# A change to a kernel

A Trainium2 kernel in Tile for eight cores. Each change is traced through the code before it is run; then its result is given, and at the end why.

## The inputs

From the reference program:

~~~python
D_MODEL = 1024
BATCH = 1
SEQ = 1024
DEPTH = 1
GRID_W = 64
CTX_LEN = 256
EPS = 1e-6
HY_WIDTH = D_MODEL // 2
HY_ORDER = 2
SHORT_CONV = 3
FILT_BANDS = 8
FILT_EMB = 1 + 2 * FILT_BANDS
FILT_HIDDEN = 64
DECAY_TARGET = 1e-2
FAST_DECAY_PCT = 0.3
SLOW_DECAY_PCT = 1.5
NA_HEADS = 8
NA_HEAD_DIM = 64
NA_WIDTH = NA_HEADS * NA_HEAD_DIM
NA_WIN_H = 8
NA_WIN_W = 16
NA_COL_BLOCK = 16
NA_COL_BAND = 32
N_EXPERTS = 16
EC_CAPACITY = 2
D_FF_EXPERT = 2816
COL_Q = 3 * HY_WIDTH
COL_K = COL_Q + NA_WIDTH
COL_V = COL_K + NA_WIDTH
COL_G_HY = COL_V + NA_WIDTH
COL_G_NA = COL_G_HY + D_MODEL
P_IN = COL_G_NA + D_MODEL
kernel_name = 'hybrid_hyena_natten_ec_dit_block'
~~~

The reference program's inputs, by name, type and shape, before any split over the cores:

~~~text
x: bfloat16 [1, 1024, 1024]
c: bfloat16 [1, 1024]
ctx: bfloat16 [1, 256, 1024]
c_ctx: bfloat16 [1024]
w_mod: bfloat16 [1, 1024, 6144]
b_mod: bfloat16 [1, 6144]
norm1_g: bfloat16 [1, 1024]
norm2_g: bfloat16 [1, 1024]
w_in: bfloat16 [1, 1024, 5120]
b_in: bfloat16 [1, 5120]
hy_short_w: bfloat16 [1, 3, 1536]
hy_short_b: bfloat16 [1, 1536]
hy_skip: bfloat16 [1, 2, 512]
filt_w1: bfloat16 [1, 17, 64]
filt_b1: bfloat16 [1, 64]
filt_w2: bfloat16 [1, 64, 64]
filt_b2: bfloat16 [1, 64]
filt_w3: bfloat16 [1, 64, 2048]
filt_freq: bfloat16 [1, 64]
na_rpb: bfloat16 [1, 8, 15, 31]
w_branch_hy: bfloat16 [1, 512, 1024]
w_branch_na: bfloat16 [1, 512, 1024]
w_out: bfloat16 [1, 1024, 1024]
w_router: bfloat16 [1, 1024, 16]
w_gate: bfloat16 [1, 16, 1024, 2816]
w_up: bfloat16 [1, 16, 1024, 2816]
w_down: bfloat16 [1, 16, 2816, 1024]
final_g: bfloat16 [1024]
~~~

## The kernel

This version passes the check below. Parts that the changes do not touch are left out, as marked.

~~~python
import math
from contextlib import ExitStack
import numpy as np
import ml_dtypes
import concourse.bass as bass
import concourse.tile as tile
from concourse import mybir
from concourse.kernels.custom_comms.mesh import (
    tile_mesh_allgather_device,
    tile_mesh_alltoall_device,
)
F32 = mybir.dt.float32
BF = mybir.dt.bfloat16
ACT = mybir.ActivationFunctionType
OP = mybir.AluOpType
AX = mybir.AxisListType
GROUPS = [list(range(8))]
L8 = ("core_a", "core_b", "hbm")
EPS = 1e-6
NEG = -1.0e30
def dbg(tc, name, ap):
    pass
def input_shard_spec():
    return {
        "w_mod": (None, None, L8),
        "b_mod": (None, L8),
        "hy_skip": (None, None, L8),
        "na_rpb": (None, L8, None, None),
        "w_gate": (None, L8, None, None),
        "w_up": (None, L8, None, None),
        "w_down": (None, L8, None, None),
    }
def _dft_tables():
# ... lines 34 to 37 left out
    for k1 in (2, 6, 4, None, 1, 3, 7, 5):
        if k1 is None:
            k = np.concatenate([16 * np.arange(64), 8 + 16 * np.arange(64)])
        else:
            k = k1 + 16 * r
        ang = 2 * np.pi * np.outer(r, k) / 2048.0
        c, s = np.cos(ang), np.sin(ang)
        if k1 is None:
            s[:, 0] = alt
            fw += [c, s]
            ci, si = sc * np.cos(ang).T.copy(), sc * np.sin(ang).T.copy()
            ci[0] = 0.5 * sc
            si[0] = 0.5 * sc * alt
            co, so = ci.copy(), si.copy()
            co[64:] *= -1
            so[64:] *= -1
            iv += [ci, si, co, so]
        else:
            fw += [c, s]
            iv += [sc * c.T, sc * s.T]
    a = np.concatenate([np.stack(fw, 1), np.stack(iv, 1)], 1)
    return np.ascontiguousarray(a.astype(np.float32))
def _ivm(s):
    return 16 + 2 * s + (2 if s > 3 else 0)
def _feats():
    L = 1024
    pos = np.arange(L, dtype=np.float64)
    t = pos / (L - 1)
    om = 2.0 * math.pi * pos / L
    bands = np.linspace(1e-4, 7, 8)
    ang = om[:, None] * bands[None]
    return np.concatenate([t[:, None], np.cos(ang), -np.sin(ang)], -1).T.astype(np.float32).copy()
def _deltas():
    mx = math.log(1e-2) / 0.3
    mn = math.log(1e-2) / 1.5
    d = -np.abs(np.linspace(mn, mx, 512)) / 1023.0
    return np.tile(d.reshape(8, 1, 64), (1, 128, 1)).astype(np.float32)
def _nat_consts():
    bf = ml_dtypes.bfloat16
    G = np.zeros((31, 127), np.float32)
    for ci in range(31):
        for m in range(127):
            if ci + m == 78:
                G[ci, m] = 1
    mask = np.zeros((128, 64), np.float32)
    for p in range(128):
        c = p % 64
        ws = min(max(c - 8, 0), 48)
        for kc in range(64):
            if not (ws <= kc < ws + 16):
                mask[p, kc] = NEG
    tri = np.triu(np.ones((128, 128), np.float32), 1)
    return G.astype(bf), mask.astype(bf), tri
def kernel(tc, ins, outs):
    nc = tc.nc
    out = outs[0]
    x, ctx = ins["x"], ins["ctx"]
    R2 = math.sqrt(0.5)
    C8, S8 = math.cos(math.pi / 8), math.sin(math.pi / 8)
    dft_d = nc.inline_tensor(_dft_tables(), name="dft_tab")
    feat_d = nc.inline_tensor(_feats(), name="feat_tab")
    delt_d = nc.inline_tensor(_deltas(), name="delta_tab")
    G_np, mask_np, tri_np = _nat_consts()
    g_d = nc.inline_tensor(G_np, name="g_tab")
    mask_d = nc.inline_tensor(mask_np, name="mask_tab")
    tri_d = nc.inline_tensor(tri_np, name="tri_tab")
    id32_d = nc.inline_tensor(np.eye(128, dtype=np.float32), name="id32_tab")
    id16_d = nc.inline_tensor(np.eye(128).astype(ml_dtypes.bfloat16), name="id16_tab")
    iota_d = nc.inline_tensor(np.arange(128, dtype=np.float32)[:, None].copy(), name="iota_tab")
    tpos_d = nc.inline_tensor(
        (np.arange(128)[:, None] + 128 * np.arange(8)[None]).astype(np.float32), name="tpos_tab"
    )
    pid = nc.sync.partition_id()
    pid_v = nc.vector.partition_id()
    es = ExitStack()
    keep = es.enter_context(tc.sbuf_pool(name="keep", bufs=1))
    ps_state = {}
    def psum_phase(bufs):
        if "es" in ps_state:
            ps_state["es"].close()
        ps_state["es"] = ExitStack()
        ps_state["pool"] = ps_state["es"].enter_context(tc.psum_pool(name="psp", bufs=1))
        ps_state["bufs"] = bufs
    PS_WIDE = dict(mm=2, tp=2, na=1)
    PS_CONV = dict(mm=1, tp=1, na=2)
    cvp = es.enter_context(tc.psum_pool(name="cvp", bufs=1))
    psum_phase(PS_WIDE)
    def bank(tag, dt=F32):
        n = 2 if tag == "na" else 1
        pool, bufs = (cvp, 2) if tag == "cv" else (ps_state["pool"], ps_state["bufs"][tag])
        return pool.tile([128, (512 if dt == F32 else 1024) * n], dt, name=tag + "_ps", tag=tag, bufs=bufs)
    wg, wu, wd = ins["w_gate"], ins["w_up"], ins["w_down"]
    chunks, loads = {}, []
    FGS = [(4 * i, min(4, 22 - 4 * i)) for i in range(6)]
# ... lines 132 to 137 left out
    SLOTS = ["A"] * 2 + ["B"] * 8 + ["C"] * 3
    SYNC = mybir.DependencyInfo(mybir.DependencyClass.Sync, mybir.DependencyReason.DATA)
    NOSYNC = mybir.DependencyInfo(mybir.DependencyClass.NoSync, mybir.DependencyReason.DATA)
    def load_next(after=()):
        i = len(loads)
        e, kind, fg = order[i]
        f0, nf = FGS[fg]
        t = wpools[SLOTS[i % 13]].tile([128, 4096], BF, name="wch", tag="wch")
        if kind == "d":
            v = t[:, 0 : 1024 * nf].rearrange("p (f n) -> p f n", f=nf)
            src = wd[0, e, 128 * f0 : 128 * (f0 + nf), :].rearrange("(f p) n -> p f n", p=128)
        else:
            v = t[:, 0 : 1024 * nf].rearrange("p (k n) -> p k n", k=8)
            src = (wg if kind == "g" else wu)[0, e, :, 128 * f0 : 128 * (f0 + nf)].rearrange("(k p) n -> p k n", p=128)
        ins_ = nc.sync.dma_start(out=v, in_=src)
        for a in after:
            tc.add_manual_dep(ins_.ins, a.ins.name, SYNC)
        loads.append(ins_)
        chunks[order[i]] = v
    id32 = keep.tile([128, 128], F32, name="id32")
    id16 = keep.tile([128, 128], BF, name="id16")
    cols = keep.tile([128, 51], F32, name="cols")
    modall = keep.tile([128, 8, 12], F32, name="modall")
    sc = keep.tile([128, 64], F32, name="sc")
    gT = keep.tile([128, 16, 128], F32, name="gT")
    wr = keep.tile([128, 8, 16], BF, name="wr")
    GWt = {}
    GWt["wrs"] = keep.tile([128, 8, 16], F32, name="wrs")
    GWt["lgB"] = keep.tile([128, 16], F32, name="lgB")
    triU = keep.tile([128, 128], F32, name="triU")
    io128 = keep.tile([128, 1], F32, name="io128")
    ones16 = keep.tile([128, 128], BF, name="ones16")
    pC_s, T1_s, T1a_s, E2_s = ExitStack(), ExitStack(), ExitStack(), ExitStack()
    rowsP = es.enter_context(tc.sbuf_pool(name="rowsP", bufs=1, side="right"))
    pC = pC_s.enter_context(tc.sbuf_pool(name="pC", bufs=1, side="right"))
    T1a = T1a_s.enter_context(tc.sbuf_pool(name="T1a", bufs=1, side="right"))
    T1 = T1_s.enter_context(tc.sbuf_pool(name="T1", bufs=1))
    E2b_s = ExitStack()
    E2b = E2b_s.enter_context(tc.sbuf_pool(name="E2b", bufs=1))
    E2 = E2_s.enter_context(tc.sbuf_pool(name="E2", bufs=1))
    xTo = T1.tile([128, 8, 128], BF, name="xTo")
    wloads = []
    N1, N2, FG, BG, BO, SW, SB = 0, 8, 16, 24, 40, 43, 49
    fbv = E2.tile([3, 2, 64], BF, name="fbv")
    for i, nm in enumerate(("filt_b1", "filt_b2", "filt_freq")):
        nc.gpsimd.dma_start(out=fbv[i : i + 1, 0, :], in_=ins[nm][:])
    nc.vector.tensor_copy(fbv[:, 1, :], fbv[:, 0, :])
    gt = pC.tile([31, 127], BF, name="gt")
    nc.gpsimd.dma_start(out=gt[:], in_=g_d[:])
    maskt = pC.tile([128, 64], BF, name="maskt")
    nc.gpsimd.dma_start(out=maskt[:], in_=mask_d[:])
    rpb = pC.tile([15, 31], BF, name="rpb")
    nc.gpsimd.dma_start(out=rpb[:], in_=ins["na_rpb"][0, 0])
    vecA = T1.tile([22, 128], BF, name="vecA")
    vecB = T1.tile([51, 128], BF, name="vecB")
    nc.gpsimd.memset(vecB[:], 0.0)
    rows = lambda t: t.rearrange("(k p) -> k p", p=128)
    drow = E2.tile([128, 64], F32, name="drow")
    nc.sync.dma_start(out=drow[:], in_=delt_d[bass.ds(pid, 1)].rearrange("a p o -> (a p) o"))
    tpos = E2.tile([128, 8], F32, name="tpos")
    nc.scalar.dma_start(out=tpos[:], in_=tpos_d[:])
    nc.scalar.dma_start(out=id16[:], in_=id16_d[:])
    nc.sync.dma_start(out=vecA[0:8, :], in_=rows(ins["c"][0]))
    nc.sync.dma_start(out=vecA[8:16, :], in_=rows(ins["c_ctx"][:]))
    nc.sync.dma_start(out=vecA[16:22, :], in_=rows(ins["b_mod"][0]))
    wmod = T1.tile([128, 8, 768], BF, name="wmod", tag="wm")
    nc.sync.dma_start(out=wmod[:], in_=ins["w_mod"][0].rearrange("(k p) n -> p k n", p=128))
    xt = T1.tile([128, 8, 1024], BF, name="xt", tag="t16")
    for h in range(2):
# ... lines 207 to 210 left out
    featT = E2b.tile([17, 1024], F32, name="featT", tag="fe")
    fw1 = E2.tile([17, 64], BF, name="fw1")
    fw2 = E2.tile([128, 64], BF, name="fw2")
    fw3 = E2.tile([128, 4, 64], BF, name="fw3")
    nc.scalar.dma_start(out=fw1[:], in_=ins["filt_w1"][0])
    for h in range(2):
        nc.scalar.dma_start(out=fw2[64 * h : 64 * h + 64, :], in_=ins["filt_w2"][0])
    nc.scalar.dma_start(out=featT[:], in_=feat_d[:])
    for h in range(2):
        nc.sync.dma_start(
            out=fw3[64 * h : 64 * h + 64],
            in_=ins["filt_w3"][0].rearrange("h (a n) -> h a n", a=4)[:, :, bass.ds(pid * 64, 64)],
        )
    skrow = E2.tile([1, 128], BF, name="skrow")
    nc.scalar.dma_start(out=skrow[:], in_=ins["hy_skip"][0].rearrange("a b -> (a b)").unsqueeze(0))
    nc.scalar.dma_start(out=id32[:], in_=id32_d[:])
    w_in = ins["w_in"]
    wv = w_in[0][:, 0:3072].rearrange("(k p) (a n) -> p k a n", p=128, a=6)
    b_in = ins["b_in"]
    nc.gpsimd.dma_start(out=vecB[N1 : N1 + 8, :], in_=rows(ins["norm1_g"][0]))
    nc.gpsimd.dma_start(out=vecB[N2 : N2 + 8, :], in_=rows(ins["norm2_g"][0]))
    nc.gpsimd.dma_start(out=vecB[FG : FG + 8, :], in_=rows(ins["final_g"][:]))
    nc.gpsimd.dma_start(out=vecB[BG : BG + 16, :], in_=rows(b_in[0, 3072:5120]))
    sw, sb = ins["hy_short_w"], ins["hy_short_b"]
    nc.sync.dma_start(
        out=vecB[BO : BO + 3, :].rearrange("g (a n) -> g a n", a=2),
# ... lines 237 to 245 left out
    wraw = T1a.tile([128, 8, 384], BF, name="wraw")
    for a in range(6):
        ld = nc.sync.dma_start(out=wraw[:, :, 64 * a : 64 * a + 64], in_=wv[:, :, a, bass.ds(pid * 64, 64)])
        wloads.append(ld)
    dfw = pC.tile([128, 16, 128], F32, name="dfw")
    nc.sync.dma_start(out=dfw[:], in_=dft_d[:, 0:16])
    ctxt = T1a.tile([128, 2, 1024], BF, name="ctxt", tag="ctxt")
    nc.sync.dma_start(out=ctxt[:], in_=ctx[0].rearrange("(b p) d -> p b d", p=128))
    nc.gpsimd.dma_start(out=wr[:], in_=ins["w_router"][0].rearrange("(k p) n -> p k n", p=128))
    nc.gpsimd.dma_start(out=triU[:], in_=tri_d[:])
    nc.gpsimd.dma_start(out=io128[:], in_=iota_d[:])
    nc.gpsimd.memset(ones16[:], 1.0)
    with tc.high_priority():
        pv = bank("tp", BF)
        nc.tensor.transpose(pv[:, 0:22], vecA[:], id16[0:22, 0:22])
        colsA = T1.tile([128, 22], F32, name="colsA")
        nc.vector.tensor_copy(colsA[:], pv[:, 0:22])
        csig = T1.tile([128, 16], F32, name="csig")
        nc.scalar.activation(csig[:], colsA[:, 0:16], ACT.Tanh, scale=0.5)
        nc.vector.tensor_scalar(csig[:], csig[:], 0.5, 0.5, OP.mult, OP.add)
        nc.vector.tensor_mul(csig[:], csig[:], colsA[:, 0:16])
        csp = T1.tile([128, 8, 2, 2], BF, name="csp")
        csv = csig[:].rearrange("p (w k) -> p k w", w=2)
        nc.vector.tensor_copy(csp[:, :, :, 0], csv)
        nc.vector.tensor_sub(csp[:, :, :, 1], csv, csp[:, :, :, 0])
        pm = bank("mm")
        for j in range(6):
            for k in range(8):
# ... lines 274 to 277 left out
        modown = T1.tile([128, 6, 2], F32, name="modown")
        modt = T1.tile([128, 6, 2, 2], F32, name="modt")
        nc.vector.tensor_copy(modt[:].rearrange("p a b c -> p (a b c)"), pm[:, 0:24])
        nc.vector.tensor_add(modown[:], modt[:, :, :, 0], modt[:, :, :, 1])
        mo_ = nc.vector.tensor_add(modown[:], modown[:], colsA[:, 16:22].unsqueeze(2).to_broadcast([128, 6, 2]))
    tile_mesh_allgather_device(
        tc, modall[:], modown[:].rearrange("p a b -> p (a b)"), "R p f -> S p R f", replica_groups=GROUPS
    )
    for ld in wloads:
        tc.add_manual_dep(ld.ins, mo_.ins.name, SYNC)
    mod = modall[:].rearrange("p r (a b) -> p (r a) b", b=2)
    def mcol(j, w=0):
        return mod[:, j, w : w + 1]
    dec = E2.tile([128, 8, 64], F32, name="dec")
    for b in range(8):
        nc.scalar.activation(dec[:, b], drow[:], ACT.Exp, scale=tpos[:, b : b + 1])
    fbc = E2.tile([128, 3], F32, name="fbc")
    pfb = bank("tp", BF)
    nc.tensor.transpose(pfb[:, 0:3], fbv[:].rearrange("a h n -> a (h n)"), id16[0:3, 0:3])
    nc.vector.tensor_copy(fbc[:], pfb[:, 0:3])
    fw1f = E2.tile([17, 64], F32, name="fw1f")
    nc.vector.tensor_copy(fw1f[:], fw1[:])
    fw2f = E2.tile([128, 64], F32, name="fw2f")
    nc.gpsimd.tensor_copy(fw2f[:], fw2[:])
    TWO_PI_HI = 6.28125
    TWO_PI_LO = 2 * math.pi - 6.28125
    MAGIC = 12582912.0
    def sin_layer(mms, bcol, name):
        h = E2.tile([128, 512], F32, name=name)
        ps = bank("mm")
        for g, (w, m) in enumerate(mms):
            nc.tensor.matmul(ps[64 * g : 64 * g + 64, :], w, m, start=True, stop=True)
        nc.vector.tensor_scalar(h[:], ps[:], fbc[:, bcol : bcol + 1], fbc[:, 2:3], OP.add, OP.mult)
        kk = E2.tile([128, 512], F32, name="kk", tag="kk")
# ... lines 312 to 320 left out
    xT = T1a.tile([128, 8, 1024], BF, name="xT")
    cT = T1a.tile([128, 8, 256], BF, name="cT")
    ssq = T1.tile([128, 10], F32, name="ssq")
    junk = T1.tile([128, 1024], BF, name="junk", tag="junk")
    def xsrc(b):
        return xt[:, b, :] if b < 8 else ctxt[:, b - 8, :]
    def xpose(b):
        ptt = bank("tp", BF)
        for k in range(8):
            nc.tensor.transpose(ptt[:, 128 * k : 128 * k + 128], xsrc(b)[:, 128 * k : 128 * k + 128], id16[:])
        dst = xT[:, :, 128 * b : 128 * b + 128] if b < 8 else cT[:, :, 128 * (b - 8) : 128 * (b - 8) + 128]
        (nc.vector.tensor_copy if b in (1, 4, 7) else nc.scalar.copy)(dst, ptt[:].rearrange("p (k t) -> p k t", k=8))
    def sumsq(b):
        nc.scalar.activation(junk[:], xsrc(b), ACT.Square, accum_out=ssq[:, b : b + 1])
    for b in range(8):
        xpose(b)
    h2h = E2.tile([128, 512], BF, name="h2h")
    h2l = E2.tile([128, 512], BF, name="h2l")
    nc.scalar.copy(h2h[:], h2f[:])
    nc.vector.tensor_sub(h2l[:], h2f[:], h2h[:])
    FU = E2.tile([128, 2, 8, 128], F32, name="FU")
    FUv = FU[:].rearrange("p a b (o n) -> p a b o n", o=2)
    for q in range(4):
        ps = bank("cv")
# ... lines 345 to 361 left out
    Fs = E2.tile([128, 8, 128], F32, name="Fs")
# ... lines 363 to 371 left out
    shp = T1.tile([128, 8, 2, 2], BF, name="shp")
    nc.vector.tensor_copy(shp[:, :, :, 0], mod[:, 0:8, :])
    nc.vector.tensor_sub(shp[:, :, :, 1], mod[:, 0:8, :], shp[:, :, :, 0])
    Whi = T1a.tile([128, 8, 384], BF, name="Whi")
    Wlo = T1a.tile([128, 8, 384], BF, name="Wlo")
# ... lines 377 to 386 left out
    zbt = T1.tile([128, 3, 2, 2], F32, name="zbt")
    nc.vector.tensor_copy(zbt[:].rearrange("p a b c -> p (a b c)"), pz[:, 0:12])
    zb = pC.tile([128, 3, 2], F32, name="zb")
    nc.vector.tensor_add(zb[:], zbt[:, :, :, 0], zbt[:, :, :, 1])
    nc.vector.tensor_add(zb[:], zb[:], cols[:, BO : BO + 3].unsqueeze(2).to_broadcast([128, 3, 2]))
    nzb = T1.tile([128, 3], F32, name="nzb")
    nc.vector.tensor_scalar(nzb[:], zb[:, :, 0], -1.0, None, OP.mult)
    swc = T1.tile([128, 2], F32, name="swc")
# ... lines 395 to 400 left out
    z3 = T1.tile([128, 3, 1026], F32, name="z3", tag="t16")
    zA, zB, zC = z3[:, 0], z3[:, 1], z3[:, 2]
    QQ = pC.tile([128, 1024], BF, name="QQ")
    KH = pC.tile([128, 1280], BF, name="KH")
    KL = pC.tile([128, 1280], BF, name="KL")
    vT_ = pC.tile([128, 1280], BF, name="vT_")
    uA = T1.tile([128, 1024], F32, name="uA", tag="wm")
    uB = T1.tile([64, 1024], F32, name="uB", tag="uB")
    vT = pC.tile([128, 8, 64], F32, name="vT")
    x1t = pC.tile([128, 8, 64], F32, name="x1t")
    x2t = pC.tile([128, 8, 64], F32, name="x2t")
    rr = T1.tile([128, 10], F32, name="rr")
    hbg = keep.tile([128, 16], F32, name="hbg")
    nc.vector.tensor_scalar(hbg[:], cols[:, BG : BG + 16], 0.5, None, OP.mult)
    rB = T1a.tile([128, 1280], F32, name="rB")
    def proj(g, hf, tag, ps=None):
        po = ps[:, 512 * hf : 512 * hf + 512] if ps is not None else None
        if ps is None:
            ps = bank(tag)
            po = ps[:]
        for i in range(16):
            k = i % 8
            w = (Whi if i < 8 else Wlo)[:, k, 128 * g : 128 * g + 128]
            nc.tensor.matmul(po, w, xT[:, k, 512 * hf : 512 * hf + 512], start=i == 0, stop=i == 15)
        return ps
    def zevac(ps, g, hf):
        o = 1 if g < 2 else 0
        sl = slice(o + 512 * hf, o + 512 * hf + 512)
        z = (zA, zB, zC)[g]
        nc.vector.tensor_mul(z[:, sl], ps, rB[:, 512 * hf : 512 * hf + 512])
    def shortconv(g, z, u, P):
        w0 = SW + 3 * g
        V = nc.vector
        V.tensor_copy(z[:, 0:1], nzb[:, g : g + 1])
        V.tensor_copy(z[:, 1025:1026], nzb[:, g : g + 1])
        nc.scalar.activation(
            u[:], z[0:P, 1:1025], ACT.Identity, bias=swc[0:P, g : g + 1], scale=cols[0:P, w0 + 1 : w0 + 2]
        )
        for d, o in ((0, 0), (2, 2)):
            w = cols[0:P, w0 + d : w0 + d + 1]
            V.scalar_tensor_tensor(u[:], z[0:P, o : o + 1024], w, u[:], OP.mult, OP.add)
    def row_stats(b0, b1, tag="na"):
        r_ = rr[:, b0:b1]
        nc.vector.tensor_scalar(r_, ssq[:, b0:b1], 1.0 / 1024, EPS, OP.mult, OP.add)
# ... lines 445 to 460 left out
    for hf in range(2):
# ... lines 462 to 464 left out
        ps = bank("mm")
# ... lines 466 to 471 left out
    for hf in range(2):
# ... lines 473 to 477 left out
    Wc = T1a.tile([128, 8, 2, 128], BF, name="Wc", tag="ctxt")
    ct_ = T1.tile([128, 256], F32, name="ct_")
    wct = T1.tile([128, 8, 128], F32, name="wct", tag="hxf")
# ... lines 481 to 488 left out
    def stage1_even(U, A, B, A0, A8, tmp):
        V = nc.vector
# ... lines 491 to 506 left out
    def stage1_odd(U, A, B, tmp, t2):
        V = nc.vector
        p2, m2 = tmp[:, 2], tmp[:, 6]
        X = t2[:, 0:4]
# ... lines 511 to 516 left out
        E = t2[:, 8:16]
# ... lines 518 to 529 left out
    KR = pC.tile([128, 8, 2, 128], F32, name="KR")
    KW = pC.tile([128, 8, 128], F32, name="KW")
    ftmp = E2b.tile([128, 12, 128], F32, name="ftmp", tag="ftmp")
    ft2w = E2b.tile([128, 18, 128], F32, name="ft2", tag="ft2")
    ft2 = ft2w[:, 0:16]
    for part, U in ((0, Fs[:]), (1, FU[:, 0])):
        fe = E2b.tile([128, 2, 4, 128], F32, name="fe", tag="fe")
        fo = E2b.tile([128, 2, 4, 128], F32, name="fo", tag="fo")
# ... lines 538 to 570 left out
    zq = T1.tile([128, 1], F32, name="zq")
    kf = T1.tile([128, 1280], F32, name="kf", tag="wm")
# ... lines 573 to 584 left out
    div = E2b.tile([128, 18, 128], F32, name="div", tag="ft2")
# ... lines 586 to 588 left out
    qf = T1.tile([128, 1024], F32, name="qf", tag="uB")
    ql = T1.tile([128, 1024], BF, name="ql", tag="junk")
    bc8 = lambda t: t.unsqueeze(2).to_broadcast([128, 8, 128])
    G = nc.gpsimd
    hxf = T1.tile([128, 8, 128], F32, name="hxf", tag="hxf")
    def f_hxf():
        G.tensor_mul(hxf[:], xTo[:], rBo[:].unsqueeze(1).to_broadcast([128, 8, 128]))
        G.tensor_mul(hxf[:], hxf[:], bc8(sc[:, 0:8]))
        G.tensor_add(hxf[:], hxf[:], bc8(mod[:, 0:8, 0]))
    def f_hx():
        hxh = NAp.tile([128, 8, 128], BF, name="hxh")
        hxl = NAp.tile([128, 8, 128], BF, name="hxl")
        st["hx"] = (hxh, hxl)
        nc.scalar.copy(hxh[:], hxf[:])
        G.tensor_sub(hxl[:], hxf[:], hxh[:])
    def f_x2():
        shortconv(1, zB, uB, 64)
        ps = bank("mm")
        for b in range(8):
            nc.tensor.transpose(ps[:, 64 * b : 64 * b + 64], uB[:, 128 * b : 128 * b + 128], id32[0:64, 0:64])
        nc.scalar.copy(x2t[:], ps[:].rearrange("p (b n) -> p b n", b=8))
    def f_q():
        nc.scalar.activation(qf[hs], zB[hs, 1:1025], ACT.Identity, bias=zq[hs], scale=0.125)
        nc.scalar.copy(QQ[hs], qf[hs])
        nc.gpsimd.tensor_sub(ql[hs], qf[hs], QQ[hs])
        nc.sync.dma_start(out=QQ[lw], in_=ql[hs])
# ... lines 615 to 634 left out
    def f_vtk():
        ps = bank("tp", BF)
        for b in range(10):
            nc.tensor.transpose(
                ps[:, 64 * b : 64 * b + 64], vT_[hs, 128 * b : 128 * b + 128], id16[hs, 64:128]
            )
        nc.vector.tensor_copy(vtk[:], ps[:, 0:512].rearrange("p (b n) -> p b n", b=8))
        nc.vector.tensor_copy(vck[:], ps[:, 512:640].rearrange("p (b n) -> p b n", b=2))
    def f_gw():
# ... lines 644 to 647 left out
        GW = G_s.enter_context(tc.sbuf_pool(name="GW", bufs=1))
        for nm in ("RCh", "RCn"):
            GWt[nm] = GW.tile([128, 8, 128], BF, name=nm)
        for nm in ("WH", "WN", "WO"):
            GWt[nm] = GW.tile([128, 8, 1024], BF, name=nm)
        GWt["mf"] = GW.tile([128, 8, 128], F32, name="mf")
        GWt["mt"] = GW.tile([128, 4, 128], F32, name="mt")
        GWt["mh"] = GW.tile([128, 8, 128], BF, name="mh")
        GWt["ml"] = GW.tile([128, 8, 128], BF, name="ml")
        GWt["xo"] = GW.tile([128, 1024], BF, name="xo")
# ... lines 658 to 664 left out
    def hl_send(src, rc, tg):
        snd = NAp.tile([128, 8, 128], BF, name="snd_" + tg, tag="snd")
        hl = NAp.tile([128, 8, 2, 64], BF, name="hl_" + tg, tag="hl")
        nc.scalar.copy(hl[:, :, 0, :], src[:])
        nc.vector.tensor_sub(hl[:, :, 1, :], src[:], hl[:, :, 0, :])
        pt_ = bank("cv" if tg == "h" else "tp", BF)
        for b in range(8):
            nc.tensor.transpose(pt_[:, 128 * b : 128 * b + 128], hl[:, b].rearrange("p a n -> p (a n)"), id16[:])
        nc.vector.tensor_copy(snd[:], pt_[:].rearrange("p (b t) -> p b t", b=8))
        if tg == "h":
            f_gw()
        tile_mesh_alltoall_device(tc, GWt[rc][:], snd[:], replica_groups=GROUPS)
    def f_merge(W_, rc, q, tag):
        ps = bank(tag)
        for i in range(4):
            j = 4 * q + i
            for R in range(8):
                nc.tensor.matmul(
                    ps[:, 128 * i : 128 * i + 128], GWt[W_][:, R, 128 * j : 128 * j + 128],
                    GWt[rc][:, R], start=R == 0, stop=R == 7,
                )
        return ps[:].rearrange("p (i t) -> p i t", i=4)
    def f_ma(q):
        def f():
            sl = slice(4 * q, 4 * q + 4)
            nc.vector.tensor_mul(GWt["mf"][:, sl], f_merge("WH", "RCh", q, "cv"), gT[:, sl])
        return f
    G_s = ExitStack()
    st = {}
    def f_na_a(b):
        def f():
# ... lines 696 to 712 left out
            mx = NAp.tile([128, 1], F32, name="mx", tag="mx", bufs=2)
            nc.vector.reduce_max(mx[:], pss[:, 0 : nk + 256], AX.X, negate=True)
            Pm = NAp.tile([128, 832], BF, name="Pm", tag="Pm", bufs=2)
            sm = NAp.tile([128, 1], F32, name="sm", tag="sm", bufs=2)
# ... lines 717 to 719 left out
    def f_na_b(b):
        def f():
# ... lines 722 to 733 left out
            PT = NAp.tile([128, 7, 128], BF, name="PT", tag="PT", bufs=2)
# ... lines 735 to 746 left out
    def long_conv(U, o, mulT, Y):
        V = nc.vector
        tmp = T2.tile([128, 12, 64], F32, name="ctmp", tag="ctmp")
        t2 = T2.tile([128, 16, 64], F32, name="ct2", tag="ct2")
        TR = [T2.tile([128, 4, 3, 64], F32, name="TR%d" % g, tag="TR%d" % g) for g in range(2)]
        YT = E2b.tile([128, 2, 4, 3, 64], F32, name="YT", tag="ftmp")
        YT = [YT[:, g] for g in range(2)]
        ZZ = E2b.tile([128, 2, 4, 2, 64], F32, name="ZZ", tag="fo")
        ZZ = [ZZ[:, g] for g in range(2)]
# ... lines 756 to 776 left out
        def pointwise(g, P):
            T = T2.tile([128, 2, 4, 2, 64], F32, name="pwt", tag="pwt")
            V.tensor_mul(T[:, 0], P, KR[:, 4 * g : 4 * g + 4, :, ko])
            V.tensor_mul(T[:, 1], P, KW[:, 4 * g : 4 * g + 4, ko].unsqueeze(2).to_broadcast([128, 4, 2, 64]))
            V.tensor_sub(YT[g][:, :, 0], T[:, 0, :, 0], T[:, 1, :, 1])
            V.tensor_add(YT[g][:, :, 1], T[:, 1, :, 0], T[:, 0, :, 1])
            V.tensor_scalar(YT[g][:, :, 2], YT[g][:, :, 0], -1.0, None, OP.mult)
# ... lines 784 to 810 left out
        cw = T2.tile([128, 16, 64], F32, name="cw", tag="ct2")
        Z0, Z1 = ZZ
        pr = lambda t: t.rearrange("p a n -> p (a n)")
        Sp2, Sm2, Ep, Em = cw[:, 0:2], cw[:, 2:4], cw[:, 4:6], cw[:, 6:8]
        V.tensor_add(Sp2, Z0[:, 0], Z0[:, 1])
# ... lines 816 to 818 left out
        q8 = E2b.tile([128, 16, 64], F32, name="q8", tag="fe")
# ... lines 820 to 827 left out
        S_p = T2.tile([128, 2, 2, 64], F32, name="S_p", tag="S_p")
        S_m = T2.tile([128, 2, 2, 64], F32, name="S_m", tag="S_m")
# ... lines 830 to 853 left out
        Gp, Gm = q8[:, 10:12], q8[:, 12:14]
        V.tensor_add(Gp, ef[:, 2:4], Ep[:, 1:2].to_broadcast([128, 2, 64]))
        V.tensor_add(Gm, ef[:, 2:4], Em[:, 1:2].to_broadcast([128, 2, 64]))
        V.tensor_add(Y[:, 1], Gp[:, 0], ef[:, 0])
        V.tensor_sub(Y[:, 5], Gp[:, 1], ef[:, 1])
        V.tensor_sub(Y[:, 7], Gm[:, 0], ef[:, 0])
        V.tensor_add(Y[:, 3], Gm[:, 1], ef[:, 1])
        V.tensor_mul(Y[:], Y[:], mulT[:])
        yield
    y1 = T2.tile([128, 8, 64], F32, name="y1")
    y2 = T2.tile([128, 8, 64], F32, name="y2")
    for _ in long_conv(vT, 0, x1t, y1):
        pass
    rpT = pC.tile([31, 16], BF, name="rpT")
    TB0 = pC.tile([128, 16, 64], BF, name="T0")
    TB1 = pC.tile([128, 16, 64], BF, name="T1")
    vtk = pC.tile([128, 8, 64], BF, name="vtk")
    vck = pC.tile([128, 2, 64], BF, name="vck")
    def f_tb():
        prp = bank("tp", BF)
        nc.tensor.transpose(prp[0:31, 0:15], rpb[:], id16[0:15, 0:15])
        nc.vector.memset(rpT[:], 0.0)
        nc.scalar.copy(rpT[:, 0:15], prp[0:31, 0:15])
        nc.gpsimd.memset(TB0[:], 0.0)
        for half in range(2):
            ps = bank("tp")
            nc.tensor.matmul(
                ps[0:64, :], id16[:, 0:64], maskt[:, 32 * half : 32 * half + 32].unsqueeze(2).to_broadcast([128, 32, 16]),
                start=True, stop=False,
            )
            for i in range(32):
                kc = 32 * half + i
                nc.tensor.matmul(
                    ps[0:64, 16 * i : 16 * i + 16], gt[:, 63 - kc : 127 - kc], rpT[:], start=False, stop=i == 31,
                )
            pv_ = ps[0:64, :].rearrange("p (k j) -> p j k", k=32)[:, 0:15, :]
            nc.scalar.copy(TB0[0:64, 0:15, 32 * half : 32 * half + 32], pv_)
        nc.sync.dma_start(out=TB0[64:128, 1:16], in_=TB0[0:64, 0:15])
        nc.gpsimd.tensor_copy(TB1[:], TB0[:])
# ... lines 893 to 895 left out
    vrow = T1.tile([32, 128], F32, name="vrow")
    vcol = T1.tile([128, 4, 8], F32, name="vcol")
    for i, c_ in enumerate((mod[:, 16:24, 0], sc[:, 16:24], mod[:, 24:32, 0], mod[:, 40:48, 0])):
        nc.gpsimd.tensor_copy(vcol[:, i], c_)
    ps = bank("tp")
    nc.tensor.transpose(ps[0:32, 0:128], vcol[:].rearrange("p a b -> p (a b)"), id32[:])
    nc.scalar.copy(vrow[:], ps[0:32, 0:128])
    drp = es.enter_context(tc.tile_pool(name="drp", bufs=1, space=bass.MemoryType.DRAM))
    drow_ = drp.tile([4, 1024], F32, name="drow_")
    nc.gpsimd.dma_start(out=drow_[:].rearrange("v (k p) -> (v k) p", p=128), in_=vrow[:])
    for i, nm in enumerate(("g1B", "s2B", "shB")):
        GWt[nm] = rowsP.tile([128, 1024], F32, name=nm, tag=nm)
        nc.gpsimd.dma_start(out=GWt[nm][:], in_=drow_[i : i + 1, :].to_broadcast([128, 1024]))
    pB = bank("na")
    for hf in range(2):
        proj(1, hf, None, pB)
        zevac(pB[:, 512 * hf : 512 * hf + 512], 1, hf)
    cv2 = long_conv(y1, 1, x2t, y2)
    next(cv2)
    next(cv2)
    f_x2()
    for _ in cv2:
        pass
    nc.vector.tensor_copy(xTo[:], xT[:, :, bass.ds(pid_v * 128, 128)])
    rBo = T1.tile([128, 128], F32, name="rBo")
# ... lines 921 to 924 left out
    NA_s = ExitStack()
    NAp = NA_s.enter_context(tc.sbuf_pool(name="NAp", bufs=1, side="right"))
    nat = NAp.tile([128, 8, 64], F32, name="nat")
    wgt = NAp.tile([128, 8, 2048], BF, name="wgt")
    def ld_wgt(h):
        nc.sync.dma_start(
            out=wgt[:, :, 1024 * h : 1024 * h + 1024],
            in_=w_in[0, :, 3072 + 1024 * h : 4096 + 1024 * h].rearrange("(k p) n -> p k n", p=128),
        )
    ld_wgt(0)
    f_q()
    ld_wgt(1)
    f_vtk()
    f_hx()
    with tc.high_priority():
        hl_send(y2, "RCh", "h")
    dbg(tc, "x2t", x2t)
# ... lines 942 to 948 left out
    for q in range(4):
        f_gate(q)()
    wrf = GWt["wrs"]
    nc.gpsimd.tensor_copy(wrf[:], wr[:])
    ps = bank("mm")
    for k in range(8):
        nc.tensor.matmul(ps[:, 0:16], mcol(24 + k).to_broadcast([128, 128]), wrf[:, k], start=k == 0, stop=k == 7)
    nc.scalar.copy(GWt["lgB"][:], ps[:, 0:16])
    nc.gpsimd.tensor_mul(wrf[:], wrf[:], sc[:, 16:24].unsqueeze(2).to_broadcast([128, 8, 16]))
    f_ma(0)()
    f_ma(1)()
# ... lines 960 to 966 left out
    psum_phase(PS_WIDE)
    keepB = es.enter_context(tc.sbuf_pool(name="keepB", bufs=1, side="right"))
    h2all = keepB.tile([128, 8, 1024], BF, name="h2all")
    x1k = keepB.tile([128, 1024], F32, name="x1k")
    wpools["B"] = es.enter_context(tc.sbuf_pool(name="wB", bufs=8, side="right"))
    for i in range(6):
        load_next([loads[-2]])
    mf, mt, mh, ml = (GWt[n] for n in ("mf", "mt", "mh", "ml"))
    T3_s = ExitStack()
    T3 = T3_s.enter_context(tc.sbuf_pool(name="T3", bufs=1))
    for q in range(2):
        sl = slice(4 * q, 4 * q + 4)
        nc.vector.tensor_mul(mt[:], f_merge("WN", "RCn", q, "mm"), gT[:, 8 + 4 * q : 12 + 4 * q])
        nc.vector.tensor_add(mf[:, sl], mf[:, sl], mt[:])
        last = nc.scalar.copy(mh[:, sl], mf[:, sl])
        nc.vector.tensor_sub(ml[:, sl], mf[:, sl], mh[:, sl])
    dbg(tc, "mf", mf)
    x1T = T3.tile([128, 8, 128], F32, name="x1T")
    lst = T3.tile([128, 4], F32, name="lst")
    nc.vector.memset(lst[:, 3:4], 1.0)
    pre = nc.scalar.activation(lst[:, 3:4], lst[:, 3:4], ACT.Sqrt)
    tc.add_manual_dep(pre.ins, last.ins.name, NOSYNC)
    pso = [bank("cv") for _ in range(2)]
    for h in range(2):
        for m, t_, k in [(m, t_, k) for q in range(2) for m, t_ in ((0, mh), (1, ml)) for k in range(4 * q, 4 * q + 4)]:
            nc.tensor.matmul(
                pso[h][:], t_[:, k], GWt["WO"][:, k, 512 * h : 512 * h + 512],
                start=(m, k) == (0, 0), stop=(m, k) == (1, 7),
            )
    plg = bank("na")
    h2tok = keepB.tile([128, 1024], BF, name="h2tok")
    junk = T3.tile([128, 512], F32, name="junk2")
    for h in range(2):
        hs_ = slice(512 * h, 512 * h + 512)
        nc.vector.tensor_mul(x1k[:, hs_], pso[h][:], GWt["g1B"][:, hs_])
        nc.vector.tensor_add(x1k[:, hs_], x1k[:, hs_], GWt["xo"][:, hs_])
        nc.scalar.activation(junk[:], x1k[:, hs_], ACT.Square, accum_out=lst[:, h : h + 1])
        ps = bank("mm")
        for i in range(4):
            k = 4 * h + i
            nc.tensor.transpose(ps[:, 128 * i : 128 * i + 128], x1k[:, 128 * k : 128 * k + 128], id32[:])
        nc.scalar.copy(x1T[:, 4 * h : 4 * h + 4], ps[:].rearrange("p (i t) -> p i t", i=4))
        for i in range(4):
            k = 4 * h + i
            nc.tensor.matmul(plg[:, 0:16], x1T[:, k], GWt["wrs"][:, k], start=k == 0, stop=k == 7)
    dbg(tc, "x1T", x1T)
    def rms_cols(ss, r):
        nc.vector.tensor_add(r, ss[:, 0:1], ss[:, 1:2])
        nc.vector.tensor_scalar(r, r, 1.0 / 1024, EPS, OP.mult, OP.add)
        nc.scalar.activation(r, r, ACT.Sqrt)
        nc.vector.reciprocal(r, r)
    r2 = lst[:, 2:3]
    rms_cols(lst, r2)
    affr = keep.tile([128, 8, 2], F32, name="affr")
    aff = T3.tile([128, 8, 2], F32, name="aff")
    affv = aff[:].rearrange("p a b -> p (a b)")
    lmx = T3.tile([128, 1], F32, name="lmx")
    lsm = T3.tile([128, 1], F32, name="lsm")
    nc.vector.scalar_tensor_tensor(affv, plg[:, 0:16], r2, GWt["lgB"][:], OP.mult, OP.add)
    nc.vector.reduce_max(lmx[:], affv, AX.X, negate=True)
    nc.scalar.activation(affv, affv, ACT.Exp, bias=lmx[:, 0:1], accum_out=lsm[:])
    nc.vector.reciprocal(lsm[:], lsm[:])
    nc.vector.tensor_scalar(affv, affv, lsm[:, 0:1], None, OP.mult)
    dbg(tc, "aff", aff)
    tile_mesh_alltoall_device(tc, affr[:], aff[:], replica_groups=GROUPS)
    h2f_ = GWt["mf"][:].rearrange("p a b -> p (a b)")
    nc.vector.scalar_tensor_tensor(h2f_, x1k[:], r2, GWt["s2B"][:], OP.mult, OP.mult)
    nc.vector.tensor_add(h2tok[:], h2f_, GWt["shB"][:])
    tile_mesh_allgather_device(tc, h2all[:], h2tok[:], "R p f -> S p R f", replica_groups=GROUPS)
    T3_s.close()
    G_s.close()
    wpools["C"] = es.enter_context(tc.sbuf_pool(name="wC", bufs=3))
    post = es.enter_context(tc.sbuf_pool(name="post", bufs=1))
    aB = post.tile([128, 2, 1024], F32, name="aB", tag="p8")
    for e in range(2):
        for q in range(2):
            ps = bank("mm")
            for i in range(4):
                R = 4 * q + i
                first = nc.tensor.transpose(
                    ps[:, 128 * i : 128 * i + 128], affr[:, R, e : e + 1].to_broadcast([128, 128]), id32[:]
                )
                if e == 0 and q == 0 and i == 0:
                    got_aff = first
            (nc.vector.tensor_copy if q else nc.scalar.copy)(aB[:, e, 512 * q : 512 * q + 512], ps[:])
    for i in range(len(order) - len(loads)):
        load_next([got_aff] if i < 1 else [loads[-2]])
    affh = post.tile([128, 8, 2, 2], BF, name="affh")
    ST = post.tile([128, 2, 1024], BF, name="ST")
    g2B = rowsP.tile([128, 1024], F32, name="g2B", tag="g1B")
    fgB = rowsP.tile([128, 1024], BF, name="fgB", tag="s2B")
    nc.gpsimd.dma_start(out=g2B[:], in_=drow_[3:4, :].to_broadcast([128, 1024]))
    nc.gpsimd.dma_start(out=fgB[:], in_=ins["final_g"][:].unsqueeze(0).to_broadcast([128, 1024]))
    gsl = post.tile([128, 2], F32, name="gsl")
    xeT = [post.tile([128, 8, 128], BF, name="xe%d" % e) for e in range(2)]
    def rank(e):
        pr = [bank("cv") for _ in range(2)]
        seq = [0, 2, 3, 5, 6, 7, 1, 4]
        for b in seq:
            V = nc.gpsimd if b in (1, 4) else nc.vector
            s_ = affr[:, b, e : e + 1]
            cm = post.tile([128, 1152], BF, name="cm", tag="cmg" if b in (1, 4) else "cm", bufs=2)
            d = slice(128 * b, 128 * b + 128)
            V.tensor_scalar(cm[:, 0 : 128 * b + 128], aB[:, e, 0 : 128 * b + 128], s_, None, OP.is_lt)
            if b < 7:
                V.tensor_scalar(cm[:, 128 * b + 128 : 1024], aB[:, e, 128 * b + 128 :], s_, None, OP.is_le)
            nc.vector.scalar_tensor_tensor(cm[:, 1024:1152], aB[:, e, d], s_, triU[:], OP.is_equal, OP.mult)
            for h in range(2):
                mm = [(slice(0, 512), slice(512 * h, 512 * h + 512))]
                if b // 4 == h:
                    o = 128 * (b % 4)
                    mm.append((slice(o, o + 128), slice(1024, 1152)))
                    if b == seq[-1]:
                        mm.reverse()
                for i, (os_, cs_) in enumerate(mm):
                    nc.tensor.matmul(
                        pr[h][:, os_], ones16[:], cm[:, cs_],
                        start=b == seq[0] and i == 0, stop=b == seq[-1] and i == len(mm) - 1,
                    )
        for h in range(2):
            nc.vector.tensor_scalar(ST[:, e, 512 * h : 512 * h + 512], pr[h][:], io128[:, 0:1], None, OP.is_equal)
    def gather(e):
        SS = post.tile([128, 8, 128], BF, name="SS", tag="SS")
        ps = bank("tp", BF)
        for b in range(8):
            nc.tensor.transpose(ps[:, 128 * b : 128 * b + 128], ST[:, e, 128 * b : 128 * b + 128], id16[:])
        nc.vector.tensor_copy(SS[:], ps[:].rearrange("p (b n) -> p b n", b=8))
        for q in range(2):
            ps = bank("mm")
            for i in range(4):
                k = 4 * q + i
                for b in range(8):
                    nc.tensor.matmul(
                        ps[:, 128 * i : 128 * i + 128], h2all[:, b, 128 * k : 128 * k + 128], SS[:, b],
                        start=b == 0, stop=b == 7,
                    )
            nc.scalar.copy(xeT[e][:, 4 * q : 4 * q + 4], ps[:].rearrange("p (i n) -> p i n", i=4))
        pg = bank("tp")
        for b in range(8):
            nc.tensor.matmul(pg[:, 0:2], SS[:, b], affh[:, b, e], start=b == 0, stop=b == 7)
        gs2 = post.tile([128, 2], F32, name="gs2", tag="gs2")
        nc.vector.tensor_copy(gs2[:], pg[:, 0:2])
        nc.vector.tensor_add(gsl[:, e : e + 1], gs2[:, 0:1], gs2[:, 1:2])
    nc.vector.tensor_copy(affh[:, :, :, 0], affr[:])
    nc.vector.tensor_sub(affh[:, :, :, 1], affr[:], affh[:, :, :, 0])
    rank(0)
    gather(0)
    rank(1)
    dbg(tc, "ST", ST)
    hT = [post.tile([128, 22, 128], BF, name="hT", tag="hT") for e in range(2)]
    yS = rowsP.tile([128, 2, 1024], BF, name="yS", tag="shB")
    def gate_up(e, i):
        f0, nf = FGS[i]
        pgt, put = bank("mm"), bank("cv")
        for kind, ps in (("g", pgt), ("u", put)):
            w = chunks[(e, kind, i)]
            for f in range(nf):
                for k in range(8):
                    nc.tensor.matmul(
                        ps[:, 128 * f : 128 * f + 128], w[:, k, 128 * f : 128 * f + 128], xeT[e][:, k],
                        start=k == 0, stop=k == 7,
                    )
        gsb = post.tile([128, 512], F32, name="gsb", tag="gsb", bufs=2)
        nc.scalar.activation(gsb[:, 0 : 128 * nf], pgt[:, 0 : 128 * nf], ACT.Silu)
        nc.vector.tensor_mul(
            hT[e][:, f0 : f0 + nf].rearrange("p f t -> p (f t)"), gsb[:, 0 : 128 * nf], put[:, 0 : 128 * nf]
        )
    def down(e, i, dhs, pd):
        f0, nf = FGS[i]
        w = chunks[(e, "d", i)]
        for f in range(nf):
            for dh in dhs:
                nc.tensor.matmul(
                    pd[:, 512 * dh : 512 * dh + 512], hT[e][:, f0 + f], w[:, f, 512 * dh : 512 * dh + 512],
                    start=f0 + f == 0, stop=f0 + f == 21,
                )
    def yscale(e, dh, pd):
        hs_ = slice(512 * dh, 512 * dh + 512)
        nc.vector.scalar_tensor_tensor(yS[:, e, hs_], pd[:, hs_], gsl[:, e : e + 1], g2B[:, hs_], OP.mult, OP.mult)
    for i in range(6):
        gate_up(0, i)
    gather(1)
    pd0 = bank("na")
    for i in range(6):
        down(0, i, (0, 1), pd0)
    for dh in range(2):
        yscale(0, dh, pd0)
    for i in range(6):
        gate_up(1, i)
    pd1 = bank("na")
    h2v = h2all[:].rearrange("p a b -> p (a b)")
    PT2 = [h2v[:, 4096 * h : 4096 * h + 4096].rearrange("p (s n) -> p s n", s=8) for h in range(2)]
    RC2 = [
        post.tile([128, 8, 512], BF, name="RC2a", tag="p8"),
        post.tile([128, 8, 512], BF, name="RC2b"),
    ]
    def combine(h):
        hs_ = slice(512 * h, 512 * h + 512)
        for s_ in range(8):
            ps = bank(("mm", "cv")[s_ % 2])
            for e in range(2):
                nc.tensor.matmul(
                    ps[:], ST[:, e, 128 * s_ : 128 * s_ + 128], yS[:, e, hs_], start=e == 0, stop=e == 1
                )
            last = (nc.scalar.copy if s_ % 2 else nc.vector.tensor_copy)(PT2[h][:, s_], ps[:])
        tile_mesh_alltoall_device(tc, RC2[h][:], PT2[h], replica_groups=GROUPS)
        return last
# ... lines 1174 to 1179 left out
    lst2 = post.tile([128, 4], F32, name="lst2")
# ... lines 1181 to 1184 left out
    tc.add_manual_dep(pre.ins, last.ins.name, NOSYNC)
    xf = rowsP.tile([128, 1024], F32, name="xf", tag="g1B")
    jk2 = post.tile([128, 512], F32, name="jk2", tag="gsb", bufs=2)
    for h in range(2):
        hs_ = slice(512 * h, 512 * h + 512)
        ps = bank("mm")
        for R in range(8):
            nc.tensor.matmul(ps[:], id16[:], RC2[h][:, R], start=R == 0, stop=R == 7)
        nc.vector.tensor_add(xf[:, hs_], ps[:], x1k[:, hs_])
        nc.scalar.activation(jk2[:], xf[:, hs_], ACT.Square, accum_out=lst2[:, h : h + 1])
    r3 = lst2[:, 2:3]
    rms_cols(lst2, r3)
    otok = post.tile([128, 1024], BF, name="otok")
    ov = out[0].rearrange("(r p) d -> p r d", p=128)
    for h in range(2):
        hs_ = slice(512 * h, 512 * h + 512)
        nc.vector.scalar_tensor_tensor(otok[:, hs_], xf[:, hs_], r3, fgB[:, hs_], OP.mult, OP.mult)
        tile_mesh_allgather_device(tc, PT2[h], otok[:, hs_], "R p f -> S p R f", replica_groups=GROUPS)
# ... lines 1203 to 1206 left out
~~~

## The check

Each version is built for the chip and then run in the instruction-level simulator with its race detector on. The run must end, and the outputs must be finite and agree with the reference within bounds. A version can fail by a data race, a semaphore race, a deadlock, NaN or inf, wrong values, a read of memory that it has not written, or a refusal by the build. The simulator fills memory that was never written with NaN and refuses most reads of bytes that still belong to an earlier tile. Tile gives a tile its slot at its first write; tiles of one tag take their slots in the order in which the code first writes them, while other ready work may be reordered; a deadlock over slots is found when the kernel is built.

## Change 1, to the kernel above

~~~diff
--- before.py
+++ after.py
@@ -103,7 +103,7 @@
     tri_d = nc.inline_tensor(tri_np, name="tri_tab")
     id32_d = nc.inline_tensor(np.eye(128, dtype=np.float32), name="id32_tab")
     id16_d = nc.inline_tensor(np.eye(128).astype(ml_dtypes.bfloat16), name="id16_tab")
-    iota_d = nc.inline_tensor(np.arange(128, dtype=np.float32)[:, None].copy(), name="iota_tab")
+    iota_d = nc.inline_tensor(np.tile(np.arange(128), (128, 1)).astype(ml_dtypes.bfloat16), name="iota_tab")
     tpos_d = nc.inline_tensor(
         (np.arange(128)[:, None] + 128 * np.arange(8)[None]).astype(np.float32), name="tpos_tab"
     )
@@ -165,8 +165,10 @@
     GWt["wrs"] = keep.tile([128, 8, 16], F32, name="wrs")
     GWt["lgB"] = keep.tile([128, 16], F32, name="lgB")
     triU = keep.tile([128, 128], F32, name="triU")
-    io128 = keep.tile([128, 1], F32, name="io128")
+    io128 = keep.tile([128, 128], BF, name="io128")
     ones16 = keep.tile([128, 128], BF, name="ones16")
+    zero16 = keep.tile([128, 128], BF, name="zero16")
+    triB = keep.tile([128, 128], BF, name="triB")
     pC_s, T1_s, T1a_s, E2_s = ExitStack(), ExitStack(), ExitStack(), ExitStack()
     rowsP = es.enter_context(tc.sbuf_pool(name="rowsP", bufs=1, side="right"))
     pC = pC_s.enter_context(tc.sbuf_pool(name="pC", bufs=1, side="right"))
@@ -255,6 +257,8 @@
     nc.gpsimd.dma_start(out=triU[:], in_=tri_d[:])
     nc.gpsimd.dma_start(out=io128[:], in_=iota_d[:])
     nc.gpsimd.memset(ones16[:], 1.0)
+    nc.gpsimd.memset(zero16[:], 0.0)
+    nc.gpsimd.tensor_copy(triB[:], triU[:])
     with tc.high_priority():
         pv = bank("tp", BF)
         nc.tensor.transpose(pv[:, 0:22], vecA[:], id16[0:22, 0:22])
@@ -864,6 +868,11 @@
     y2 = T2.tile([128, 8, 64], F32, name="y2")
     for _ in long_conv(vT, 0, x1t, y1):
         pass
+    pB = bank("na")
+    for hf in range(2):
+        proj(1, hf, None, pB)
+        zevac(pB[:, 512 * hf : 512 * hf + 512], 1, hf)
+    f_q()
     rpT = pC.tile([31, 16], BF, name="rpT")
     TB0 = pC.tile([128, 16, 64], BF, name="T0")
     TB1 = pC.tile([128, 16, 64], BF, name="T1")
@@ -906,10 +915,6 @@
     for i, nm in enumerate(("g1B", "s2B", "shB")):
         GWt[nm] = rowsP.tile([128, 1024], F32, name=nm, tag=nm)
         nc.gpsimd.dma_start(out=GWt[nm][:], in_=drow_[i : i + 1, :].to_broadcast([128, 1024]))
-    pB = bank("na")
-    for hf in range(2):
-        proj(1, hf, None, pB)
-        zevac(pB[:, 512 * hf : 512 * hf + 512], 1, hf)
     cv2 = long_conv(y1, 1, x2t, y2)
     next(cv2)
     next(cv2)
@@ -932,7 +937,6 @@
             in_=w_in[0, :, 3072 + 1024 * h : 4096 + 1024 * h].rearrange("(k p) n -> p k n", p=128),
         )
     ld_wgt(0)
-    f_q()
     ld_wgt(1)
     f_vtk()
     f_hx()
@@ -1026,11 +1030,12 @@
     nc.vector.reduce_max(lmx[:], affv, AX.X, negate=True)
     nc.scalar.activation(affv, affv, ACT.Exp, bias=lmx[:, 0:1], accum_out=lsm[:])
     nc.vector.reciprocal(lsm[:], lsm[:])
-    nc.vector.tensor_scalar(affv, affv, lsm[:, 0:1], None, OP.mult)
+    fin = nc.vector.tensor_scalar(affv, affv, lsm[:, 0:1], None, OP.mult)
     dbg(tc, "aff", aff)
     tile_mesh_alltoall_device(tc, affr[:], aff[:], replica_groups=GROUPS)
     h2f_ = GWt["mf"][:].rearrange("p a b -> p (a b)")
-    nc.vector.scalar_tensor_tensor(h2f_, x1k[:], r2, GWt["s2B"][:], OP.mult, OP.mult)
+    h2i = nc.vector.scalar_tensor_tensor(h2f_, x1k[:], r2, GWt["s2B"][:], OP.mult, OP.mult)
+    tc.add_manual_dep(h2i.ins, fin.ins.name, NOSYNC)
     nc.vector.tensor_add(h2tok[:], h2f_, GWt["shB"][:])
     tile_mesh_allgather_device(tc, h2all[:], h2tok[:], "R p f -> S p R f", replica_groups=GROUPS)
     T3_s.close()
@@ -1059,38 +1064,36 @@
     nc.gpsimd.dma_start(out=fgB[:], in_=ins["final_g"][:].unsqueeze(0).to_broadcast([128, 1024]))
     gsl = post.tile([128, 2], F32, name="gsl")
     xeT = [post.tile([128, 8, 128], BF, name="xe%d" % e) for e in range(2)]
+    SSt = [post.tile([128, 8, 128], BF, name="SS%d" % e, tag="SS%d" % e) for e in range(2)]
     def rank(e):
-        pr = [bank("cv") for _ in range(2)]
-        seq = [0, 2, 3, 5, 6, 7, 1, 4]
-        for b in seq:
-            V = nc.gpsimd if b in (1, 4) else nc.vector
+        cnt = bank("cv")
+        te = post.tile([128, 8, 128], BF, name="te", tag="te")
+        for b in range(8):
+            nc.gpsimd.tensor_scalar(te[:, b], aB[:, e, 128 * b : 128 * b + 128], affr[:, b, e : e + 1], None, OP.is_equal)
+        nc.gpsimd.tensor_mul(te[:], te[:], triB[:].unsqueeze(1).to_broadcast([128, 8, 128]))
+        nc.tensor.matmul(cnt[:, 0:8], zero16[:], ones16[:, 0:8], start=True, stop=False)
+        for b in range(8):
             s_ = affr[:, b, e : e + 1]
-            cm = post.tile([128, 1152], BF, name="cm", tag="cmg" if b in (1, 4) else "cm", bufs=2)
-            d = slice(128 * b, 128 * b + 128)
-            V.tensor_scalar(cm[:, 0 : 128 * b + 128], aB[:, e, 0 : 128 * b + 128], s_, None, OP.is_lt)
+            cm = post.tile([128, 1024], BF, name="cm", tag="cm", bufs=3)
+            n = 128 * b + 128
+            nc.vector.tensor_scalar(cm[:, 0:n], aB[:, e, 0:n], s_, None, OP.is_lt)
             if b < 7:
-                V.tensor_scalar(cm[:, 128 * b + 128 : 1024], aB[:, e, 128 * b + 128 :], s_, None, OP.is_le)
-            nc.vector.scalar_tensor_tensor(cm[:, 1024:1152], aB[:, e, d], s_, triU[:], OP.is_equal, OP.mult)
-            for h in range(2):
-                mm = [(slice(0, 512), slice(512 * h, 512 * h + 512))]
-                if b // 4 == h:
-                    o = 128 * (b % 4)
-                    mm.append((slice(o, o + 128), slice(1024, 1152)))
-                    if b == seq[-1]:
-                        mm.reverse()
-                for i, (os_, cs_) in enumerate(mm):
-                    nc.tensor.matmul(
-                        pr[h][:, os_], ones16[:], cm[:, cs_],
-                        start=b == seq[0] and i == 0, stop=b == seq[-1] and i == len(mm) - 1,
-                    )
-        for h in range(2):
-            nc.vector.tensor_scalar(ST[:, e, 512 * h : 512 * h + 512], pr[h][:], io128[:, 0:1], None, OP.is_equal)
-    def gather(e):
-        SS = post.tile([128, 8, 128], BF, name="SS", tag="SS")
+                nc.vector.tensor_scalar(cm[:, n:1024], aB[:, e, n:], s_, None, OP.is_le)
+            for c in range(8):
+                nc.tensor.matmul(cnt[:, c : c + 1], cm[:, 128 * c : 128 * c + 128], ones16[:, 0:1], start=False, stop=False)
+        for b in range(8):
+            nc.tensor.matmul(cnt[:, b : b + 1], te[:, b], ones16[:, 0:1], start=False, stop=b == 7)
+        rk = post.tile([128, 8], F32, name="rk", tag="rk", bufs=2)
+        nc.vector.tensor_copy(rk[:], cnt[:, 0:8])
+        for b in range(8):
+            nc.vector.tensor_scalar(SSt[e][:, b], io128[:], rk[:, b : b + 1], None, OP.is_equal)
+    def slots(e):
         ps = bank("tp", BF)
         for b in range(8):
-            nc.tensor.transpose(ps[:, 128 * b : 128 * b + 128], ST[:, e, 128 * b : 128 * b + 128], id16[:])
-        nc.vector.tensor_copy(SS[:], ps[:].rearrange("p (b n) -> p b n", b=8))
+            nc.tensor.transpose(ps[:, 128 * b : 128 * b + 128], SSt[e][:, b], id16[:])
+        nc.vector.tensor_copy(ST[:, e], ps[:])
+    def gather(e):
+        SS = SSt[e]
         for q in range(2):
             ps = bank("mm")
             for i in range(4):
@@ -1112,6 +1115,7 @@
     rank(0)
     gather(0)
     rank(1)
+    slots(0)
     dbg(tc, "ST", ST)
     hT = [post.tile([128, 22, 128], BF, name="hT", tag="hT") for e in range(2)]
     yS = rowsP.tile([128, 2, 1024], BF, name="yS", tag="shB")
@@ -1146,6 +1150,7 @@
     for i in range(6):
         gate_up(0, i)
     gather(1)
+    slots(1)
     pd0 = bank("na")
     for i in range(6):
         down(0, i, (0, 1), pd0)
~~~

### Trace

1. Hunks in order.
   - `iota_d`: fp32 `[128,1]` becomes bf16 `[128,128]`, each row 0..127.
   - `keep`: `io128` becomes `[128,128]` BF; `zero16` and `triB` are new, 256 bytes per partition each.
   - Two GpSimd writes: memset of `zero16`, copy of `triU` to `triB`.
   - `pB` (tag "na"), `proj(1, ...)`, `zevac` move above `f_tb`'s definition, and `f_q()` follows them; both old places are removed. Tags "uB" (`qf`), "junk" (`ql`), buffers `zB`, `QQ`.
   - `h2i` gets a NoSync edge on `fin`.
   - `rank` is rewritten: one "cv" bank instead of two, new tags "te", "rk", "SS0", "SS1"; "cm" has three slots, "cmg" is gone.
   - `slots(e)` writes `ST`; `gather` takes `SSt[e]`. Calls: `slots(0)` after `rank(1)`, `slots(1)` after `gather(1)`.

2. Constants. `np.tile(np.arange(128),(128,1))` is 128×128, and integers 0..127 are exact in bf16. The GpSimd DMA is bf16 to bf16, same shape, no cast. The only printed use of `io128` is inside the rewritten `rank`. `triB` holds 0/1, exact; its copy follows `nc.gpsimd.dma_start(out=triU[:], ...)`, and the read of `triU` is a tracked access for which Tile emits the wait.

3. Moved projection. `proj` reads `Whi`, `Wlo`, `xT` and `zevac` reads `rB`, all in T1a. The new place is earlier than the old one, so a pool open at the old place is open here, and its printed writers stand before long_conv's first call. `pB` needs tag "na", which both `PS_WIDE` and `PS_CONV` contain, two banks wide. `hf=0` writes columns 1..512 of `zB`, `hf=1` columns 513..1024. `f_q` reads `zB[hs, 1:1025]`: exactly those, written just before.

4. Does `f_q` running before `f_x2` break tag "uB"? `uB` and `qf` share one slot. Formerly `f_x2` wrote `uB` first and `qf` came second. Now the ScalarE activation into `qf[hs]` comes first; its readers are the `QQ` copy and the `ql` subtraction, both inside `f_q`. The slot is assigned at first write, so `qf` takes it, is released after the subtraction, and `uB` gets it at `f_x2`'s activation. The only printed accesses of `uB` are in `f_x2`, which writes the whole tile before it transposes it. No printed access of `uB` precedes `f_q` and none of `qf` follows it, so the lifetimes do not cross. Lines 445 to 477 are partly left out; nothing there is assumed.

5. Other names in `f_q`. `ql` takes tag "junk" after `junk`, whose printed accesses are in `sumsq`; the order of those two tiles does not change. `zq` is allocated well before; its writer, and the definitions of `hs` and `lw`, are in left-out lines. `hs` and `zq` belong with `kf` above; this cannot be seen directly. `f_x2` then writes `z[:, 0:1]` and `z[:, 1025:1026]`, columns that `f_q` does not read. `QQ` is in pC and its later reads are dependencies that Tile tracks. Nothing printed rewrites it between.

6. NoSync edge. Both `h2i` and `fin` are VectorE instructions and `fin` comes first in the code. The call has the form of `tc.add_manual_dep(pre.ins, last.ins.name, NOSYNC)`, where the first argument is the later one. `fin` depends on `affv` and `lsm`, not on `h2f_`, so no cycle arises. `h2i`'s data come from `x1k`, `r2`, `s2B`, each with its own tracked dependency.

7. `rank` arithmetic. For b=0, `cm[:,0:128]` is `a_j < s_p` and `cm[:,128:1024]` is `a_j <= s_p`. For b=3, n=512. For b=7, n=1024 and the second instruction is skipped, so all 1024 columns are still written. `matmul(cnt[:, c:c+1], cm[:,128c:...], ones16[:,0:1])` gives at partition j the sum over p of `cm[p,128c+j]`: the number of tokens ahead of 128c+j. The old form put that sum in every partition with tokens along columns; this is its transpose. `te[p,b,j]` is equality inside block b times `triB`, 1 where j > p; it adds earlier equal tokens into column b. Ties are each counted once, as before.

8. Do 8 columns in one bank lose sums? The first matmul, `start=True`, writes zeros over `cnt[:,0:8]` on all 128 partitions. The Trainium skill's PSUM page states that `first_mm` clears the bits of the bank and quadrants, then sets those of the written columns, and that a later matmul without the flag adds where the bit is set. All 64 `cm` matmuls and 8 `te` matmuls use `start=False`, so each adds. Nothing reopens the bank with a second start. `stop` only on b=7 has no hardware effect by that page. `rk` copies columns 0..7 after the last write, all written.

9. Operands. GpSimd reads SBUF only (`aB`, `affr`, `triB`, `te`), and its `tensor_scalar` with an fp32 pointer scalar and bf16 output was already used for b in (1,4). The broadcast `triB[:].unsqueeze(1)` is a step of 0 in a free dim. `cnt` is fp32, so no low-precision sum. VectorE reads PSUM once per instruction. `rk` is an fp32 `[P,1]` scalar against bf16 `io128`; VectorE computes in fp32, so ranks up to 1023 compare exactly, and ranks above 127 match nothing.

10. Slots and waits. "cm" has 8 tiles in 3 slots; tile 3 waits for PE's 8 matmuls on tile 0, which need only `zero16` and `cm`. `te` for e=1 waits for rank 0's `te` matmuls, which precede it on PE. "cv" has 2 slots and rank takes one each, so pressure falls. `te` does not depend on any `cm`, nor `cm` on `te`: no circle.

11. `SSt[e][j,b,n]` is 1 where n equals the rank of token 128b+j, which is what the old transposed `SS` held. `gather(0)` follows `rank(0)`, `gather(1)` follows `rank(1)`. `slots` transposes each 128×128 block in bf16 into a bf16 "tp" bank of 1024 columns and copies to `ST[:, e]`, 1024 wide. The only printed reader of `ST` left is `combine`, after both calls. The two `SSt` tiles have separate tags, so `SSt[1]` in `rank(1)` does not wait for the slot of `SSt[0]`, which is read until `slots(0)`.

12. Space, late phase, bytes per partition: keep about 12,300, rowsP 12,288, keepB 22,528, weights 13×8,192 = 106,496, post about 48,900 (SS 4,096, te 2,048, cm 6,144 included). The sum is about 202,500 against about 212,800; over 10,000 are left. Earlier phases grow by about 770 bytes; their total cannot be formed.

13. Weighing. No fault found. The riskiest new access is the first write of `qf` ahead of `uB` on their one slot; it closes because all `qf` reads are inside `f_q` and the printed `uB` accesses all lie in the later `f_x2`. Next is the shared `cnt` bank, closed by the single zeroing `start=True` matmul. Remaining doubt lies in left-out lines that may touch `uB`, and in early-phase space. A pass is expected.

Verdict before the run: it passes the check (chance of passing: 82 in 100).

### Result

The version passed the check.

## Why change 1 passed

A near version was refused by the build:

~~~text
AssertionError: tensor_tensor on nc.gpsimd: is_equal with in0 dt.float32, in1 dt.float32 and out dt.bfloat16 has no Pool-engine datapath: with a floating-point out the Pool engine runs only pow, or add, subtract and mult on floating-point inputs (neuron-cc: NCC_IBIR766 "the Pool engine only supports pow/add/subtract/mult for float TensorTensor", or NCC_IXCG966 / NCC_IXCG083 when in0 is a 32- or 64-bit integer); use nc.vector.tensor_tensor
~~~

From that version to this one:

~~~diff
--- before.py
+++ after.py
@@ -1069,8 +1069,6 @@
         cnt = bank("cv")
         te = post.tile([128, 8, 128], BF, name="te", tag="te")
-        nc.gpsimd.tensor_tensor(
-            te[:], aB[:, e].rearrange("p (b n) -> p b n", b=8),
-            affr[:, :, e : e + 1].to_broadcast([128, 8, 128]), OP.is_equal,
-        )
+        for b in range(8):
+            nc.gpsimd.tensor_scalar(te[:, b], aB[:, e, 128 * b : 128 * b + 128], affr[:, b, e : e + 1], None, OP.is_equal)
         nc.gpsimd.tensor_mul(te[:], te[:], triB[:].unsqueeze(1).to_broadcast([128, 8, 128]))
         nc.tensor.matmul(cnt[:, 0:8], zero16[:], ones16[:, 0:8], start=True, stop=False)
~~~

The place where the near version broke was the tie mask `te`, which `rank` now builds on GpSimd. The near version compared two tensors in one instruction: `nc.gpsimd.tensor_tensor(te[:], aB..., affr..., OP.is_equal)`. The build refused it: with a floating-point output the Pool engine's two-tensor form runs only pow, add, subtract and mult. The rule comes from the message.

This version keeps the comparison legal by making it eight single-tensor instructions, `nc.gpsimd.tensor_scalar(te[:, b], aB[:, e, ...], affr[:, b, e : e + 1], None, OP.is_equal)`. Each compares a 128-column block with a per-partition scalar. The passing kernel already ran `is_lt` and `is_le` in that form on GpSimd for b in (1, 4). The following `nc.gpsimd.tensor_mul` is a two-tensor mult on bf16 inputs, which the message's list allows.

The values hold too. One `start=True` matmul writes zeros to `cnt[:, 0:8]` and leaves those bits set, so the 72 later `start=False` matmuls all add, as the PSUM page describes. In the moved `f_q`, `qf` is written and read before `f_x2` first writes `uB` on the same slot.

On a chip. No chip run of this version is shown, and a pass in the simulator leaves that open.

The trace in hindsight. The forecast was right. Step 9 decided it: it compared the GpSimd `tensor_scalar` with the form already used for b in (1, 4); its clause about operands did not name the two-tensor restriction, and the `tensor_mul` was not tested against it. Step 8 holds: 64 `cm` and 8 `te` matmuls follow one zeroing start.

Step 5 holds on the printed lines for tag "junk": no other tile of that tag is printed in that pool. Step 3 gives a false reason where it says that a pool open at the old place is open at the earlier one: `drp` is opened between the two. Its conclusion holds because T1a is opened far above both places. Step 10 is false where it says that the matmuls on tile 0 "need only `zero16` and `cm`": they also read `ones16`, which is set early and adds no circle.

Steps 4 and 5 rested partly on left-out lines for `uB`, `zq`, `hs` and `lw`; step 12's early-phase space could not be formed. The pass settles these doubts for the simulator and build.

To carry over. When a comparison is moved to GpSimd, check whether it is a two-tensor or a tensor-and-scalar instruction: here the build refused `is_equal` between two tensors with a floating-point output and accepted it against a per-partition scalar.
